# Attention, feed-forward and top-four mixture-of-experts layers fused over 256 rows

A Trainium2 kernel in Tile, and a series of changes to it. Each change is traced through the code, then its result is given.

The kernel runs 256 rows through attention branches, a gated feed-forward part, a second attention and pooling part, and a mixture of 32 experts. Weights stream from HBM into ring tiles by DMAs issued from SP; `over_rest` issues its weight DMAs from ScalarE. PE and SP follow program order under `manual_schedule`; the other engines are ordered by data dependencies, by slots that pass on when a tile's accessors are done, and by `issue_after`. In the expert part, `y` holds four PSUM banks that `y_init` opens with `x2m` and every later product adds to. Routing builds `pos` and `G`, a copy `placed` swaps the expert with the largest `cnt` into column `HOT`, and the loop gathers rows by one-hot matmuls, runs `hidden`, `turn` and a down projection, and combines into `y`.

## The inputs

The reference program's inputs, by name, type and shape:

~~~text
x: float32 [1, 256, 1024]
norm_mix_g: float32 [1, 1024]
w_in: float32 [1, 1024, 5136]
b_gate: float32 [1, 2, 1024]
w_alpha_up: float32 [1, 16, 256]
b_alpha: float32 [1, 256]
gla_norm_g: float32 [1, 512]
w_branch_sb: float32 [1, 512, 1024]
w_branch_gla: float32 [1, 512, 1024]
w_out: float32 [1, 1024, 1024]
norm_ffn_g: float32 [1, 1024]
w_ffn_in: float32 [1, 1024, 5632]
conv_w: float32 [1, 3, 2816]
conv_b: float32 [1, 2816]
w_ffn_out: float32 [1, 2816, 1024]
norm_final_g: float32 [1024]
positions_2: int32 [1, 256]
g_attn_norm_2: float32 [1, 1024]
w_in_2: float32 [1, 1024, 928]
w_pool_2: float32 [1, 4, 128, 128]
b_pool_2: float32 [1, 4, 128]
pool_scale_2: float32 [1, 512]
g_q_a_2: float32 [1, 256]
w_q_b_2: float32 [1, 256, 768]
g_kv_a_2: float32 [1, 128]
w_kv_b_2: float32 [1, 128, 1024]
g_out_pool_2: float32 [1, 512]
g_out_attn_2: float32 [1, 512]
w_out_2: float32 [1, 1024, 1024]
g_ffn_norm_2: float32 [1, 1024]
w_router_2: float32 [1, 1024, 32]
b_router_2: float32 [1, 32]
w_gate_up_2: float32 [1, 32, 1024, 2048]
b_gate_up_2: float32 [1, 32, 2048]
w_down_2: float32 [1, 32, 1024, 1024]
b_down_2: float32 [1, 32, 1024]
g_final_2: float32 [1024]
~~~

## The kernel

This version passes the check below. Parts that the changes do not touch are left out, as marked.

~~~python
from contextlib import ExitStack
import numpy as np
import concourse.bass as bass
import concourse.tile as tile
from concourse import mybir
F32 = mybir.dt.float32
F32R = mybir.dt.float32r
BF16 = mybir.dt.bfloat16
I32 = mybir.dt.int32
U32 = mybir.dt.uint32
AF = mybir.ActivationFunctionType
OP = mybir.AluOpType
AX = mybir.AxisListType
PSUM = bass.MemoryType.PSUM
PE = mybir.EngineType.PE
P = 128
T = 256
D = 1024
DC = 8
NF = 22
NE = 32
CAP = 64
EPS = 1e-6
NEG = -1.0e30
RING_A = 3
RING_B = 2
RING_X = 2
RING_C = 4
RING = RING_A + RING_B + RING_X + RING_C
HOT = 16
HOT_FROM = 4
HOT_TO = 30
QSCALE = 96.0 ** -0.5
ALPHA = 1.702
LIMIT = 7.0
VEC = {}
# ... lines 37 to 42 left out
NVEC = _n
CST = {}
# ... lines 45 to 49 left out
NCST = _n
# ... lines 51 to 63 left out
TWO_PI = 6.283185307179586
MAGIC = 12582912.0
PI_LO = 3.1415925
TWO_PI_PARTS = (6.28125, 0.0019350051879882812, 3.0199159795074593e-07)
W_IN_ORDER = (("gqk", 1536), ("gv", 2048), ("sbq", 0), ("sbk", 512), ("sbv", 1024), ("gr", 2560),
# ... lines 69 to 72 left out
    def put(name, v):
        (a, b), m = (CST[name], c) if name in CST else (CS1[name], c1)
        m[:, a:b] = v
# ... lines 76 to 155 left out
def build(nc, tc, a, out, dump=lambda name, ap: None, upto=99):
# ... lines 157 to 162 left out
    with ctx:
        enter = ctx.enter_context
        enter(tc.manual_schedule(engines={PE, mybir.EngineType.SP}))
        cp = enter(tc.tile_pool(name="cp", bufs=1))
        ring = [enter(tc.tile_pool(name="ra", bufs=RING_A))] * RING_A
        rx = enter(tc.tile_pool(name="rx", bufs=RING_X))
        aux = enter(tc.tile_pool(name="aux", bufs=4, space=PSUM))
        front = ExitStack()
        fenter = front.enter_context
        mmp = fenter(tc.tile_pool(name="mm", bufs=4, space=PSUM))
        hls = [fenter(tc.tile_pool(name="hl", side="right", bufs=2))] * 2
        fc = fenter(tc.tile_pool(name="fc", side="right", bufs=1))
        rs = fenter(tc.tile_pool(name="rs", side="right", bufs=1))
        phase = ExitStack()
        ctx.push(phase)
        def table(name, after=None):
            phase.close()
            with tc.issue_after(after.ins) if after else ExitStack():
                pre = tc.keep_in_program_order(nc.scalar.preload_act_table_set(name))
            phase.enter_context(tc.issue_after(pre.ins if hasattr(pre, "ins") else pre))
        LNEXP = "natural_log_exp_and_others"
        table(LNEXP)
        def load(pool, name, shape, ap, rows=P):
            t = pool.tile(shape, F32, name=name)
            nc.sync.dma_start(out=t if rows == P else t[0:rows, :], in_=ap)
            return t
        def ring_tile():
            ring.append(ring.pop(0))
            return ring[-1].tile([P, 4096], F32, name="w")
        def wload(ap, n=4096):
            t = ring_tile()
            nc.sync.dma_start(out=t[:, :n], in_=ap)
            return t
        who, who_at = {}, []
        def eload(i, t=None, cuts=(0, 4096)):
            if t is None:
                t = ring_tile()
            src = a["wexp"][i // 6, i % 6]
            if HOT_FROM <= i // 6 <= HOT_TO:
                if i // 6 not in who:
                    who.clear()
                    who[i // 6] = nc.values_load(who_at[0][0:1, i // 6:i // 6 + 1], engines=[mybir.EngineType.SP],
                                                 min_val=0, max_val=NE - 1)
                src = a["wexp"][bass.ds(who[i // 6], 1), i % 6].rearrange("o p n -> (o p) n")
            for p, q in zip(cuts, cuts[1:]):
                nc.sync.dma_start(out=t[:, p:q], in_=src[:, p:q])
            return t
        def bank(pool, name):
            return pool.tile([P, 512], F32, name=name)
        xs = ExitStack()
        hl0 = hls[0]
        hls.append(xs.enter_context(tc.tile_pool(name="hx", side="right", bufs=1)))
        def hl_tiles(shape, name=""):
            hls.append(hls.pop(0))
            return [hls[-1].tile(shape, F32R, name=name + n) for n in ("hi", "lo")]
        xhl = rx.tile([P, 4096], F32, name="w")
        halves = [xhl[:, i * 2048:(i + 1) * 2048].rearrange("p (k t) -> p k t", k=DC).bitcast(F32R) for i in range(2)]
        xsq = rx.tile([P, 4096], F32, name="w")
# ... lines 221 to 230 left out
        def vec(name, j=0, n=1):
            s = VEC[name][0]
            return vecs[:, s + j:s + j + n]
        def const(name):
            (s, e), t = (CST[name], cst) if name in CST else (CS1[name], cst1)
            return t[:, s:e]
        def const2(name):
            s, e = CS2[name]
            return cst2[:, s:e]
        ident = const2("ident")
        ones = cp.tile([P, P], F32, name="ones")
        nc.vector.memset(ones, 1.0)
        def rstd(ps, n, name, y=None):
            u = rs.tile([P, T], F32, name="rs_u")
            l = rs.tile([P, T], F32, name="rs_l")
            if y is None:
                y = rs.tile([P, T], F32, name=name)
# ... lines 248 to 255 left out
        def split(src, n, name=""):
            hi, lo = hl_tiles([P, n], name)
            act(hi, src, AF.Copy)
            vtt(lo, src, hi[:].bitcast(F32), op=OP.subtract)
            return hi, lo
        def split3(src, k, n):
            hi, lo = hl_tiles([P, 1024])
            hv = hi[:].rearrange("p (k n) -> p k n", k=k)
            lv = lo[:].rearrange("p (k n) -> p k n", k=k)
            act(hv, src, AF.Copy)
            vtt(lv, src, hv.bitcast(F32), op=OP.subtract)
            return hv, lv
        def unit_b(ps, hv, lv, xh, xl, nk, k0=0, k1=None, start=True):
            ks = range(k0, nk if k1 is None else k1)
            for k in ks:
                mm(ps, hv[:, k, :], xh[:, k, :], start=start and k == 0, stop=False, skip_group_check=True)
                mm(ps, hv[:, k, :], xl[:, k, :], start=False, stop=False, skip_group_check=True)
            for k in ks:
                mm(ps, lv[:, k, :], xh[:, k, :], start=False, stop=k == nk - 1, skip_group_check=True)
        def tile_b(w, nk, xh, xl, evac, units=4, late=0, cut=0):
            wv = w[:, :nk * units * 128].rearrange("p (k n) -> p k n", k=nk)
            per = 1024 // (nk * 128)
# ... lines 278 to 315 left out
        def run(gen):
            for _ in gen:
                pass
        def fill(gens, n):
            for _ in range(n):
                while gens:
                    try:
                        next(gens[0])
                        break
                    except StopIteration:
                        gens.pop(0)
        def colsum(sq, nk, ps, start=True, stop=True):
            for k in range(nk):
                mm(ps, ones, sq[:, k, :], start=start and k == 0, stop=stop and k == nk - 1, skip_group_check=True)
# ... lines 330 to 338 left out
        ap1 = ats.enter_context(tc.tile_pool(name="ap1", side="right", bufs=1))
        tp = ats.enter_context(tc.tile_pool(name="tp", side="right", bufs=2))
        cst = load(ap1, "cst", [P, NCST], a["cst"])
        nones = ap1.tile([P, P], F32R, name="nones")
        suf = ap1.tile([P, P], F32R, name="suf")
# ... lines 344 to 348 left out
        def s2():
            return ap1.tile([P, 512], F32, name="s2", bufs=3)
# ... lines 351 to 353 left out
        gqk = ap1.tile([P, 4, T], F32, name="gqk")
        gq, gk = gqk[:, 0:2, :], gqk[:, 2:4, :]
        vv = ap1.tile([P, 4, 512], F32, name="vv")
        gv, sbv = vv[:, 0:2, :], vv[:, 2:4, :]
        qk = ap1.tile([P, 8, T], F32, name="qk")
        sbq, sbk = qk[:, 0:4, :], qk[:, 4:8, :]
        gr = ap1.tile([P, 4, T], F32, name="gr")
        gates = ap1.tile([P, 16, T], F32, name="gates")
        r0 = rs.tile([P, T], F32, name="r")
        rcol = fc.tile([P, 2], F32, name="rcol")
        r0b = r0[:].unsqueeze(1).to_broadcast([P, 2, T])
        def ev_cols(dst, scale=None):
            def f(j, ps):
                o, i = dst[:, 2 * j:2 * j + 2, :], ps[:].rearrange("p (a t) -> p a t", a=2)
                if scale is None:
                    vtt(o, i, r0b, op=OP.mult)
                else:
                    stt(o, i, scale, r0b, op0=OP.mult, op1=OP.mult)
            return f
        def ev_gqk(j, ps):
            ev_cols((gq, gk)[j], (0.125, None)[j])(0, ps)
        def ev_rows(dst):
            def f(tt, ps):
                act(dst[:, tt, :], ps, AF.Copy, scale=rcol[:, tt:tt + 1])
            return f
        def later(f):
            yield from f()
# ... lines 381 to 388 left out
        wgs = tuple(ap1.tile([P, DC, 16], F32R, name=n) for n in ("wgh", "wgl"))
# ... lines 390 to 393 left out
        gaT = ap1.tile([16, T], F32, name="gaT")
# ... lines 395 to 417 left out
        ls = ap1.tile([P, 2, 256], F32, name="ls")
# ... lines 419 to 429 left out
        cums = ap1.tile([P, 2, 4, 64], F32, name="ls")
# ... lines 431 to 433 left out
        qdki = ap1.tile([P, 4, T], F32, name="qdki")
        qd, ki = qdki[:, 0:2, :], qdki[:, 2:4, :]
        ke = ap1.tile([P, 2, T], F32, name="ke")
        fl = lambda t: (t if isinstance(t, bass.AP) else t[:]).rearrange("p k t -> p (k t)")
        dec = ap1.tile([P, 2, 4], F32, name="dec")
# ... lines 439 to 450 left out
        gm = ap1.tile([P, 1, 128], I32, name="gm")
        nc.vector.tensor_copy(gm[:, 0, :], const("glamask"))
        attT = ap1.tile([P, 2, 4, 128], F32, name="attT")
# ... lines 454 to 467 left out
        ket = ap1.tile([P, 2, 2, 128], F32, name="ls")
# ... lines 469 to 484 left out
        S = ap1.tile([P, 3, 2, 128], F32, name="S")
# ... lines 486 to 504 left out
        og_s = ap1.tile([P, 2, 2, T], F32, name="gqk")
        gsq = ap1.tile([P, 2, 512], F32, name="attT")
# ... lines 507 to 514 left out
        gl = ap1.tile([P, 2, 512], F32, name="qdki")
# ... lines 516 to 521 left out
        bmask = ap1.tile([P, 128], BF16, name="bmask")
        nc.vector.tensor_copy(bmask, const("sbmask"))
        bid = fc.tile([P, 128], BF16, name="bid")
        nc.vector.tensor_copy(bid, ident)
        sh = ap1.tile([P, 4, T], F32R, name="sh")
        sl = ap1.tile([P, 4, T], F32R, name="sl")
        fill(fillers, 5)
        def sb_z(h):
# ... lines 530 to 537 left out
            l = tp.tile([P, 512], F32, name="t1")[:, :384]
            sp = tp.tile([P, 512], F32, name="t2")[:, :384]
# ... lines 540 to 543 left out
            parts = [ap1.tile([P, 384], F32R, name="sph", bufs=2), tp.tile([P, 512], F32R, name="t3")[:, :384]]
# ... lines 545 to 548 left out
        def sb_c(z, parts):
            for i, sp in enumerate(parts):
                mm(z[:, 0:256], suf, sp[:, 0:256], start=False, stop=False, skip_group_check=True)
                mm(z[:, 128:256], nones, sp[:, 256:384], start=False, stop=False, skip_group_check=True)
                mm(z[:, 256:384], suf, sp[:, 256:384], start=False, stop=i == 1, skip_group_check=True)
            w = tp.tile([P, 512], F32, name="t3")[:, :384]
            sb_step.append(act(w, z[:, :384], AF.Exp))
            return w
        def sb_o(h, w, ops):
            o = ops[(h % 2) * 64:(h % 2) * 64 + 64, 0:256]
            mm(o, sbv[:, 0, h * 64:(h + 1) * 64], w[:, 0:256], start=True, stop=False, skip_group_check=True)
            mm(o[:, 128:256], sbv[:, 1, h * 64:(h + 1) * 64], w[:, 256:384], start=False, stop=True,
               skip_group_check=True)
# ... lines 562 to 573 left out
        gh = ap1.tile([P, 4, T], F32R, name="gqk")
        glo = ap1.tile([P, 4, T], F32R, name="attT")
        def gla_gate(h):
            sg = s2()[:, 0:T]
            act(sg, gr[:, h, :], AF.Exp, scale=-1.0)
            nc.gpsimd.tensor_scalar(sg, sg, 1.0, None, op0=OP.add)
            nc.vector.reciprocal(sg, sg)
            nc.gpsimd.tensor_tensor(gr[:, h, :], gr[:, h, :], sg, op=OP.mult)
            o = gl[:, h % 2, (h // 2) * 256:(h // 2 + 1) * 256]
            stt(o, o, vec("gla_norm", h), gr[:, h, :], op0=OP.mult, op1=OP.mult)
            act(gh[:, h, :], o, AF.Copy)
            vtt(glo[:, h, :], o, gh[:, h, :].bitcast(F32), op=OP.subtract)
# ... lines 586 to 597 left out
        def branch_split(c2):
            return [split3(v[:, :, c2 * 256:(c2 + 1) * 256], 4, 256) for v in wv[::-1]][::-1]
        first = branch_split(0)
        table("silu_and_others")
        posi = ap1.tile([P, T], I32, name="posi")
        nc.sync.dma_start(out=posi, in_=a["pos"].to_broadcast([P, T]))
        rope = const("rope")
        cs = fc.tile([P, T], F32, name="cs")
# ... lines 606 to 620 left out
        bg2 = fc.tile([P, 16], F32, name="bg2")
        vts(bg2, vec("b_gate", 0, 16), 0.5, None, op0=OP.mult)
        dump("ogla", gh.bitcast(F32))
        yh = ap1.tile([P, DC, T], F32R, name="vv")
        yl = ap1.tile([P, DC, T], F32R, name="qk")
        for c2 in range(4):
# ... lines 627 to 634 left out
            ya = tp.tile([P, 512], F32, name="t1")
            yb = tp.tile([P, 512], F32, name="t2")
# ... lines 637 to 647 left out
        xq = tp.tile([P, 2, T], F32, name="t1")
        def ev_out(t0):
            def f(j, ps):
# ... lines 651 to 653 left out
                q = tp.tile([P, 2, T], F32, name="t3")
# ... lines 655 to 670 left out
        def ffn_split(w, i, done=()):
            v = w[:].rearrange("p (k n) -> p k n", k=DC)
            return tuple(zip(*[*done, *[split3(v[:, :, (2 * i + s) * 128:(2 * i + s + 1) * 128], DC, 128)
                                        for s in range(len(done), 2)]]))
# ... lines 675 to 684 left out
        ring.extend([enter(tc.tile_pool(name="rb", side="left", bufs=RING_B))] * RING_B)
        tp = xs.enter_context(tc.tile_pool(name="fp", side="right", bufs=2))
        table("gelu_apprx_tanh_and_others")
        acc = [bank(aux, "aux") for _ in range(4)]
        apad = [tp.tile([P, T + 2], F32, name="apad%d" % i, bufs=1) for i in range(2)]
# ... lines 690 to 692 left out
        def ffn_pair(j, hv, lv):
# ... lines 694 to 698 left out
            g = tp.tile([P, T], F32, name="ffg")
            vtt(g, ps[:, T:2 * T], rf, op=OP.mult)
            b = tp.tile([P, T], F32, name="ffb")
# ... lines 702 to 706 left out
            hi = tp.tile([P, T], F32R, name="ffh", bufs=4)
            lo = tp.tile([P, T], F32R, name="ffl", bufs=4)
# ... lines 709 to 711 left out
        def ffn_out(k, hv, lv, cs=range(8), first=False, last=False):
            hi, lo = actq[k]
            for c in cs:
                o = acc[c // 2][:, (c % 2) * T:(c % 2 + 1) * T]
                w1 = hv[:, c * 128:(c + 1) * 128]
                w2 = lv[:, c * 128:(c + 1) * 128]
                mm(o, w1, hi, start=first and c % 2 == 0, stop=False, skip_group_check=True)
                mm(o, w1, lo, start=False, stop=False, skip_group_check=True)
                mm(o, w2, hi, start=False, stop=last, skip_group_check=True)
# ... lines 721 to 745 left out
        bX = enter(tc.tile_pool(name="bX", side="left", bufs=1))
        bx = ExitStack()
        b2x = bx.enter_context(tc.tile_pool(name="b2x", side="left", bufs=1))
        X = bX.tile([P, DC, T], F32, name="X")
        vh = b2x.tile([P, DC, T], F32R, name="vh")
        vl = b2x.tile([P, DC, T], F32R, name="vl")
        gfa = fc.tile([P, DC], F32, name="gfa")
# ... lines 753 to 761 left out
        for c2 in range(4):
            q = tp.tile([P, 2, 2, T], F32, name="nsq", bufs=2)
# ... lines 764 to 767 left out
            for i in range(2):
                q_ = tp.tile([P, T], F32, name=("ffh", "ffl")[i], bufs=4)
                vtt(q_, q[:, i, 0, :], q[:, i, 1, :], op=OP.add)
                sums.append(q_)
        y12 = b2x.tile([P, 2, T], F32, name="y12")
        r1, r12 = y12[:, 0, :], y12[:, 1, :]
        r12b = r12.unsqueeze(1).to_broadcast([P, 2, T])
        def norms():
# ... lines 776 to 779 left out
            u12 = tp.tile([P, 2, T], F32, name="u12", bufs=1)
            l12 = tp.tile([P, 2, T], F32, name="l12", bufs=1)
# ... lines 782 to 794 left out
        def ev_qkv(j, ps):
            if j == 0:
                vtt(qkv["qkl"][:, 0:2, :], ps[:].rearrange("p (a t) -> p a t", a=2), r12b, op=OP.mult)
            else:
                vtt(qkv["qkl"][:, 2, :], ps[:, 0:T], r12, op=OP.mult)
                vtt(qkv["kr"], ps[0:64, T:2 * T], r12[0:64, :], op=OP.mult)
# ... lines 801 to 807 left out
        b2 = front.enter_context(tc.tile_pool(name="b2", side="right", bufs=1))
        b3x = ExitStack()
        b3 = b3x.enter_context(tc.tile_pool(name="b3", side="right", bufs=1))
# ... lines 811 to 817 left out
        qkl = qkv["qkl"] = b3.tile([P, 3, T], F32, name="qkl")
        krd = b3.tile([P, T], F32, name="kr")
        kr = qkv["kr"] = krd[0:64, :]
        run(head)
        upad = b2.tile([P, 4, T + 16], F32, name="pa")
        nc.gpsimd.memset(upad[:, :, 0:16], 0.0)
        def ev_u(j, ps):
            vtt(upad[:, 2 * j:2 * j + 2, 16:], ps[:].rearrange("p (a t) -> p a t", a=2), r12b, op=OP.mult)
        ufill = [tile_b(w2s[1], DC, vh, vl, ev_u)]
        fill(ufill, 1)
        q2 = b3.tile([P, 3, T], F32, name="diff")
# ... lines 829 to 832 left out
        ra = rb = b3.tile([P, 2, T], F32, name="pt")
# ... lines 834 to 851 left out
        q4 = b2x.tile([P, 8, T], F32, name="vh")
        k4 = b2x.tile([P, 8, T], F32, name="vl")
        for i in range(2):
            nc.vector.tensor_copy(k4[64:128, 4 * i:4 * i + 4, :], krd[64:128, :].unsqueeze(1).to_broadcast([64, 4, T]))
        V = b3.tile([P, 2, 512], F32, name="V")
# ... lines 857 to 878 left out
        sA = b2.tile([P, 4, T + 16], F32, name="pb")
        sB = b3.tile([P, 4, T + 16], F32, name="pc")
        W = T + 16
# ... lines 882 to 886 left out
        tmp = b3.tile([P, 4, 16], F32, name="ptmp")
        diff = b3.tile([P, 4, T], F32, name="diff")
        yp = b3.tile([P, 4, T], F32, name="pc")
# ... lines 890 to 895 left out
        q3 = b2.tile([P, 4, T], F32, name="pb")
        mh = b2.tile([P, DC, T], F32R, name="wq")
        ml = [b2.tile([P, 4, T], F32R, name=n) for n in ("wkv", "pa")]
        def pool_mix():
            for p in range(2):
                ps = bank(mmp, "mm")
                for i in range(2):
                    g = 2 * p + i
                    mm(ps[:, i * T:(i + 1) * T], wpool[:, g, :], diff[:, g, :], start=True, stop=True)
                for i in range(2):
                    g = 2 * p + i
                    vts(yp[:, g, :], ps[:, i * T:(i + 1) * T], vec("b_pool", g), vec("pool_scale", g),
                        op0=OP.add, op1=OP.mult)
                act(q3[:, 2 * p:2 * p + 2, :], yp[:, 2 * p:2 * p + 2, :], AF.Square)
            dump("yp", yp)
            yield
            ps = bank(mmp, "mm")
            colsum(q3, 4, ps[:, 0:T])
            r = rstd(ps[:, 0:T], 512, "r")
            for c in range(4):
                stt(yp[:, c, :], yp[:, c, :], vec("out_pool", c), r, op0=OP.mult, op1=OP.mult)
                if c % 2 == 1:
                    act(mh[:, c - 1:c + 1, :], yp[:, c - 1:c + 1, :], AF.Copy)
                    vtt(ml[0][:, c - 1:c + 1, :], yp[:, c - 1:c + 1, :], mh[:, c - 1:c + 1, :].bitcast(F32), op=OP.subtract)
            yield
        bmla = b3.tile([P, 128], BF16, name="bmla")
        nc.vector.tensor_copy(bmla, const("mlamask"))
        prt = {}
        def mla_s(h):
# ... lines 925 to 929 left out
            mx = b3.tile([P, 2], F32, name="mx", bufs=3)
# ... lines 931 to 933 left out
            if h % 2 == 0:
                prt[0] = b3.tile([P, 2, 384], F32, name=("qkl", "diff")[(h // 2) % 2])
            pr = prt[0][:, h % 2, :]
            sm = b3.tile([P, 2], F32, name="sm", bufs=3)
# ... lines 938 to 943 left out
        def mla_t(h, pr):
            ps = bank(mmp, "mm")
            for i in range(3):
                nc.tensor.transpose(ps[:, i * 128:(i + 1) * 128], pr[:, i * 128:(i + 1) * 128], ident)
            pt = b3.tile([P, 384], F32, name=("pt", "wpool")[h % 2])
            nc.scalar.copy(pt, ps[:, 0:384])
            return pt
# ... lines 951 to 963 left out
        def heads():
            prs, pts = {}, {}
            for i in range(8 + 4):
                if i < 8:
                    prs[i] = mla_s(i)
                    prs_done[0] = i == 7
                    yield
                if 0 <= i - 2 < 8:
                    pts[i - 2] = mla_t(i - 2, prs.pop(i - 2))
                    yield
                if i >= 4 and i % 2 == 0:
                    mla_o((i - 4) // 2, [pts.pop(i - 4), pts.pop(i - 3)])
                    yield
        yb = [[bank(aux, "aux") for _ in range(2)] for _ in range(2)]
        def out_part(half, ys, first):
            for k in range(4):
                kc = 4 * half + k
                hi, lo = split(wo2[half][:, k * 1024:(k + 1) * 1024], 1024)
                for tt in range(2):
                    s_ = slice(tt * 128, (tt + 1) * 128)
                    for nh in range(2):
                        n_ = slice(nh * 512, (nh + 1) * 512)
                        for part in range(3):
                            mm(ys[tt][nh], ml[half][:, k, s_] if part == 1 else mh[:, kc, s_], (hi, hi, lo)[part][:, n_],
                               start=first and k == 0 and part == 0, stop=k == 3 and part == 2, skip_group_check=True)
                    yield
        def residual():
            for tt in range(2):
                for c in range(DC):
                    mm(yb[tt][c // 4][:, (c % 4) * 128:(c % 4 + 1) * 128], X[:, c, tt * 128:(tt + 1) * 128], ident,
                       start=c % 4 == 0, stop=False, skip_group_check=True)
                yield
        pm_ = pool_mix()
        hd = heads()
# ... lines 998 to 1000 left out
        for step, _ in enumerate(hd):
# ... lines 1002 to 1006 left out
            if prs_done[0] and len(wexp) < RING - RING_C - 1:
                bx.close()
                ring[:0] = [enter(tc.tile_pool(name="rc", side="left", bufs=1))]
                wexp.append(eload(len(wexp)))
            if step >= 14:
                fill(outp, 1)
        b3x.close()
        ring[:0] = [enter(tc.tile_pool(name="re", side="left", bufs=1))]
        wexp.append(eload(len(wexp)))
        fill(outp, 99)
        wexp.append(eload(len(wexp)))
        x2m = bX.tile([P, 2, D], F32, name="X")
        x2 = x2m
        for tt in range(2):
            for nh in range(2):
                nc.scalar.copy(x2[:, tt, nh * 512:(nh + 1) * 512], yb[tt][nh])
        ya = [[bank(aux, "aux") for _ in range(2)] for _ in range(2)]
        op1 = out_part(1, ya, True)
        for _ in range(3):
            next(op1)
        sta = bank(mmp, "mm")
        for tt in range(2):
            for c in range(4):
                mm(sta[:, tt:tt + 1], q3[:, c, tt * 128:(tt + 1) * 128], ones[:, 0:1], start=c == 0, stop=c == 3)
        run(op1)
        wexp.append(eload(len(wexp)))
        rt_ = b2.tile([P, 2], F32, name="rt_")
        ssq = bX.tile([P, 2, 2], F32, name="ssq")
        vts(rt_, sta[:, 0:2], 1.0 / 512, EPS, op0=OP.mult, op1=OP.add)
        act(rt_, rt_, AF.Ln)
        act(rt_, rt_, AF.Exp, scale=-0.5)
        for tt in range(2):
            for nh in range(2):
                n_ = slice(nh * 512, (nh + 1) * 512)
                stt(x2m[:, tt, n_], ya[tt][nh], rt_[:, tt:tt + 1], x2[:, tt, n_], op0=OP.mult, op1=OP.add)
                act(q3[:, 2 * tt:2 * tt + 2, :].rearrange("p a t -> p (a t)"), x2m[:, tt, n_], AF.Square,
                    accum_out=ssq[:, tt, nh:nh + 1])
        dump("x2", x2m)
        front.close()
        ring[:0] = [enter(tc.tile_pool(name="rd", side="left", bufs=RING_C - 2))] * (RING_C - 2)
        mo = enter(tc.tile_pool(name="mo", side="right", bufs=1))
        rt = ExitStack()
        rp = rt.enter_context(tc.tile_pool(name="rp", side="right", bufs=1))
        pgu = enter(tc.tile_pool(name="pgu", bufs=1, space=PSUM))
        pg = enter(tc.tile_pool(name="pg", bufs=2, space=PSUM))
# ... lines 1052 to 1056 left out
        rm, tr_u, tr_l = (mo.tile([P, 2], F32, name=n) for n in ("rm", "tr_u", "tr_l"))
# ... lines 1058 to 1063 left out
        vts(tr_l, tr_l, -0.5, 1.5, op0=OP.mult, op1=OP.add)
        vtt(rm, rm, tr_l, op=OP.mult)
        hT = mo.tile([P, 2, DC, 128], F32, name="xl")
        banks = [bank(pg, "tr"), bank(pg, "tr"), bank(pgu, "g"), bank(pgu, "u")]
        for tt in range(2):
            for nh in range(2):
                ps = banks[2 * tt + nh]
                for j in range(4):
                    nc.tensor.transpose(ps[:, j * 128:(j + 1) * 128],
                                        x2m[:, tt, nh * 512 + j * 128:nh * 512 + (j + 1) * 128], ident)
                o = hT[:, tt, 4 * nh:4 * nh + 4, :].rearrange("p a b -> p (a b)")
                (nc.scalar.copy if nh == 0 else nc.vector.tensor_copy)(o, ps)
        y = [[bank(aux, "aux") for _ in range(2)] for _ in range(2)]
        def y_init(tt, nh):
            mm(y[tt][nh], ident, x2m[:, tt, nh * 512:(nh + 1) * 512], start=True, stop=False, skip_group_check=True)
        lt = bank(pg, "tr")
        for tt in range(2):
# ... lines 1081 to 1083 left out
                   skip_group_check=True)
        lts = rp.tile([P, T], F32, name="lts")
        nc.vector.tensor_copy(lts, lt[:, 0:T])
        lps = bank(pg, "tr")
        for tt in range(2):
            mm(lps[:, tt * NE:(tt + 1) * NE], lts[:, tt * 128:(tt + 1) * 128], const2("sel"), start=True, stop=True)
        y_init(0, 0)
        y_init(0, 1)
        lg = rp.tile([P, 2, NE], F32, name="lg")
        mx = rp.tile([P, 2, 8], F32, name="rmx")
        ix = rp.tile([P, 2, 8], U32, name="rix")
        ixf = rp.tile([P, 2, 4], F32, name="rixf")
        g4 = rp.tile([P, 2, 4], F32, name="g4")
        gs = rp.tile([P, 2], F32, name="gs")
        for tt in range(2):
            stt(lg[:, tt, :], lps[:, tt * NE:(tt + 1) * NE], rm[:, tt:tt + 1], br, op0=OP.mult, op1=OP.add)
            nc.vector.max(mx[:, tt, :], lg[:, tt, :])
            nc.vector.max_index(ix[:, tt, :], mx[:, tt, :], lg[:, tt, :])
        dump("lg", lg)
        nc.vector.tensor_copy(ixf, ix[:, :, 0:4])
        oh = rp.tile([P, 8, NE], F32, name="roh")
        og = rp.tile([P, 8, NE], F32, name="rog")
        flat8 = lambda t: t[:].rearrange("p a b -> p (a b)").unsqueeze(2).to_broadcast([P, 8, NE])
        vtt(oh, const2("iota32").unsqueeze(1).to_broadcast([P, 8, NE]), flat8(ixf), op=OP.is_equal)
        M = rp.tile([P, 2, NE], F32, name="M")
        G = mo.tile([P, 2, NE], F32, name="G")
        nc.vector.tensor_reduce(M, oh[:].rearrange("p (t k) e -> p t e k", t=2), axis=AX.X, op=OP.add)
        xn = [mo.tile([P, 2, D], F32R, name=n) for n in ("xh", "xl")]
        for tt in range(2):
            act(xn[0][:, tt, :], x2m[:, tt, :], AF.Copy, scale=rm[:, tt:tt + 1])
        ps = bank(pgu, "g")
        uex = const2("uex")
# ... lines 1116 to 1122 left out
        pos = mo.tile([P, 2, NE], F32, name="pos1")
        stt(pos[:].rearrange("p a e -> p (a e)"), ps[:, 0:64], 1.0, M[:].rearrange("p a e -> p (a e)"),
            op0=OP.add, op1=OP.mult)
        iota = const2("iota")
        def onehots(es, scale, name, block=0, pool=None, ts=nc.gpsimd.tensor_scalar, pos=None):
            pos = placed if pos is None else pos
            t = (pool or wk).tile([P, 2, len(es) * CAP], F32 if scale else F32R, name=name)
            for i, e in enumerate(es):
                for tt in range(2):
                    o, r = t[:, tt, i * CAP:(i + 1) * CAP], iota[:, block * CAP:(block + 1) * CAP]
                    if scale:
                        ts(o, r, pos[:, tt, e:e + 1], scale(e, tt), op0=OP.is_equal, op1=OP.mult)
                    else:
                        made[0] = ts(o, r, pos[:, tt, e:e + 1], None, op0=OP.is_equal)
            return t
        def gcol(e, tt):
            return placed[:, 5 + tt, e:e + 1]
        def gcol_own(e, tt):
            return G[:, tt, e:e + 1]
        made = [None]
        first_oh = onehots([0, 1], None, "oh", pool=mo, ts=vts, pos=pos)
        room_x = bX.tile([P, 2 * D], F32, name="X")
        rooms = {"xg": room_x[:, 0:D], "ds": room_x[:, D:2 * D]}
        xg = rooms["xg"].rearrange("p (k n) -> p k n", k=DC)
        rest_of = ExitStack()
        after = made[0].ins
        first_ps = [bank(pg, "tr") for _ in range(2)]
        def rows_lo(tt):
            with tc.issue_after(after):
                return stt(xn[1][:, tt, :], x2m[:, tt, :], rm[:, tt:tt + 1], xn[0][:, tt, :].bitcast(F32),
                           op0=OP.mult, op1=OP.subtract)
        def first_gather(part, tt, b):
            for j in range(4):
                c = b * 4 + j
                mm(first_ps[b][:, j * 128:(j + 1) * 128], xn[part][:, tt, c * 128:(c + 1) * 128], first_oh[:, tt, :],
                   start=part == 0 and j == 0 and tt == 0, stop=part == 1 and j == 3 and tt == 1, skip_group_check=True)
        def first_evac(b):
            cs_ = slice(b * 4, b * 4 + 4)
            with tc.issue_after(after):
                return vtt(xg[:, cs_, :], first_ps[b][:].rearrange("p (a b) -> p a b", a=4),
                           gf2[:, cs_].unsqueeze(2).to_broadcast([P, 4, 128]), op=OP.mult)
        for b in range(2):
            for tt in range(2):
                first_gather(0, tt, b)
        after = rows_lo(0).ins
        for b in range(2):
            first_gather(1, 0, b)
        after = rows_lo(1).ins
        for b in range(2):
            first_gather(1, 1, b)
            evac1 = first_evac(b)
        bgu = mo.tile([P, 2, 512], F32R, name="bgu")
        bgf = bgu[:].rearrange("p a n -> p (a n)")
        act(bgf, bgs, AF.Copy)
        rest_of.enter_context(tc.issue_after(evac1.ins))
        vtt(bgf[64:128, :], bgs[64:128, :], bgf[64:128, :].bitcast(F32), op=OP.subtract)
        for tt in range(2):
            vts(g4[:, tt, :], mx[:, tt, 0:4], mx[:, tt, 0:1], None, op0=OP.subtract)
            act(g4[:, tt, :], g4[:, tt, :], AF.Exp, accum_out=gs[:, tt:tt + 1])
        nc.vector.reciprocal(gs, gs)
        vtt(g4, g4, gs[:].unsqueeze(2).to_broadcast([P, 2, 4]), op=OP.mult)
        vtt(og, oh, flat8(g4), op=OP.mult)
        nc.vector.tensor_reduce(G, og[:].rearrange("p (t k) e -> p t e k", t=2), axis=AX.X, op=OP.add)
        cnt = rp.tile([P, NE], F32, name="cnt")
        cm = rp.tile([P, 8], F32, name="cm")
        ci = rp.tile([P, 8], U32, name="ci")
        cif = rp.tile([P, 1], F32, name="cif")
        em = rp.tile([P, 1, NE], F32, name="em")
        emi = rp.tile([P, 1, NE], I32, name="emi")
        stt(cnt, tot[:, 0:32], 1.0, const2("swap"), op0=OP.add, op1=OP.mult)
        nc.vector.max(cm, cnt)
        nc.vector.max_index(ci, cm, cnt)
        nc.vector.tensor_copy(cif, ci[:, 0:1])
        vts(em[:, 0, :], const2("iota32"), cif[:, 0:1], None, op0=OP.is_equal)
        nc.vector.tensor_copy(emi, em)
        tabx = rp.tile([P, 1024], F32, name="bgs")
        tab, tabm = (tabx[:, i * 512:i * 512 + 7 * NE].rearrange("p (a e) -> p a e", e=NE) for i in range(2))
        nc.scalar.copy(tab[:, 0:2, :], pos)
        nc.scalar.copy(tab[:, 2:4, :], const2("selb").rearrange("p (a e) -> p a e", a=2))
        nc.scalar.copy(tab[:, 4, :], const2("iota32"))
        nc.scalar.copy(tab[:, 5:7, :], G)
        tabs = rp.tile([P, 7], F32, name="tabs")
        placed = mo.tile([P, 7, NE], F32, name="placed")
        nc.vector.tensor_copy(placed, tab)
        vtt(tabm, tab, em[:].to_broadcast([P, 7, NE]), op=OP.mult)
        nc.vector.tensor_reduce(tabs, tabm, axis=AX.X, op=OP.add)
        nc.vector.copy_predicated(placed, emi[:].to_broadcast([P, 7, NE]), tab[:, :, HOT:HOT + 1].to_broadcast([P, 7, NE]))
        nc.vector.tensor_copy(placed[:, :, HOT], tabs)
        selb = mo.tile([P, 2, NE], F32R, name="selb")
        nc.vector.tensor_copy(selb, placed[:, 2:4, :])
        idp = mo.tile([1, NE], I32, name="idp")
        nc.vector.tensor_copy(idp, placed[0:1, 4, :])
        who_at.append(idp)
        cf = rp.tile([1, 3, NE], F32, name="cf")
        over = rp.tile([1, 8], F32, name="over")
        word = mo.tile([1, 8], I32, name="word")
        for b in range(3):
            stt(cf[:, b, :], tot[0:1, 0:32], float((b + 1) * CAP), const2("pow2")[0:1, :], op0=OP.is_gt, op1=OP.mult)
        vtt(em[0:1, 0, :], em[0:1, 0, :], cf[:, 0, :], op=OP.mult)
        vtt(cf[:, 0, :], cf[:, 0, :], em[0:1, 0, :], op=OP.subtract)
        nc.vector.tensor_reduce(over[:, 0:6], cf[:].rearrange("p b (h e) -> p (b h) e", h=2), axis=AX.X, op=OP.add)
        nc.vector.tensor_reduce(over[:, 6:7], over[:, 0:6], axis=AX.X, op=OP.add)
        nc.vector.tensor_copy(over[:, 7:8], over[:, 6:7])
        nc.vector.tensor_copy(word, over)
        rest_of.close()
        rt.close()
        wk = enter(tc.tile_pool(name="wk", side="right", bufs=1))
        def gather(xg, oh, n, part):
            per = 512 // n
            ps = bank(pg, "tr")
            for j in range(per):
                c = part * per + j
                for i in range(4):
                    mm(ps[:, j * n:(j + 1) * n], xn[i // 2][:, i % 2, c * 128:(c + 1) * 128], oh[:, i % 2, :],
                       start=i == 0, stop=i == 3)
            cs_ = slice(part * per, (part + 1) * per)
            vtt(xg[:, cs_, :], ps[:].rearrange("p (a b) -> p a b", a=per),
                gf2[:, cs_].unsqueeze(2).to_broadcast([P, per, n]), op=OP.mult)
        def scatter(og, ot):
            ops = bank(pg, "tr")
            for tt in range(2):
                nc.tensor.transpose(ops[:, tt * 128:(tt + 1) * 128], og[:, tt, :], ident)
            nc.scalar.copy(ot, ops[:, 0:T])
        def picked(sel):
            t = wk.tile([P, 2 * CAP], F32R, name="pick", bufs=2)
            nc.gpsimd.tensor_copy(t[:].rearrange("p (a n) -> p a n", a=2), sel.to_broadcast([P, 2, CAP]))
            return t
        def hidden(e, xg, wg, wu, um, late=False, own=False):
            gu = [bank(pgu, "g"), bank(pgu, "u")]
            pick = picked(const2("selb").rearrange("p (a e) -> p a e", a=2)[:, :, e:e + 1] if own or late else selb[:, :, e:e + 1])
            for i, ws in enumerate((wg, wu)):
                if not late:
                    mm(gu[i], pick, bgu[:, i, :], start=True, stop=False, skip_group_check=True)
                for k in range(DC):
                    if late and k == DC - 1:
                        mm(gu[i], pick, bgu[:, i, :], start=False, stop=False, skip_group_check=True)
                    for hf in range(2):
                        mm(gu[i][hf * 64:hf * 64 + 64, :], xg[:, k, :],
                           ws[k // 4][:, (k % 4) * D + hf * 512:(k % 4) * D + (hf + 1) * 512],
                           start=late and k == 0, stop=k == DC - 1, skip_group_check=True)
                t = wk.tile([P, 512], F32, name="sg")
                if i == 0:
                    vts(um, gu[0], LIMIT, None, op0=OP.min)
                    act(t, um, AF.Sigmoid, scale=ALPHA)
                    vtt(um, um, t, op=OP.mult)
                else:
                    vts(t, gu[1], LIMIT, -LIMIT, op0=OP.min, op1=OP.max)
                    stt(um, t, 1.0, um, op0=OP.add, op1=OP.mult)
        def turn(um, at=None):
            ps = bank(pg, "tr")
            for j in range(4):
                nc.tensor.transpose(ps[:, j * 128:(j + 1) * 128], um[:, j * 128:(j + 1) * 128], ident)
            if at is None:
                at = wk.tile([P, 4, 2, CAP], F32, name="sg")
            nc.scalar.copy(at[:], ps[:].rearrange("p (a b c) -> p a b c", a=4, b=2))
            return at
        def down(at, wd):
            ps = bank(pg, "tr")
            for k in range(DC):
                for dh in range(2):
                    mm(ps[dh * 64:dh * 64 + 64, :], at[:, k % 4, k // 4, :],
                       wd[k // 4][:, (k % 4) * D + dh * 512:(k % 4) * D + (dh + 1) * 512],
                       start=k == 0, stop=k == DC - 1, skip_group_check=True)
            return ps
        def down_half(at, wdh):
            ps = bank(pg, "tr")
            for k in range(DC):
                for c in range(2):
                    mm(ps[c * 64:c * 64 + 64, 0:256], at[:, k % 4, k // 4, :],
                       wdh[:, k * 512 + c * 256:k * 512 + (c + 1) * 256], start=k == 0, stop=k == DC - 1,
                       skip_group_check=True)
            return ps
        def over_if(e, block):
            w = words[2 * (block - 1) + e // 16]
            return tc.If(((w >> (e % 16)) & 1) > 0, preferred_fallthrough_block=False)
        def over_hidden(e, wg, wu, room, block, own=False):
            xg_ = room[:, 0:512].rearrange("p (k n) -> p k n", k=DC)
            gather(xg_, onehots([e], None, "oh1", block, pos=pos if own else None), CAP, 0)
            hidden(e, xg_, wg, wu, room[:, 512:1024], own=own)
        def over_down(e, wd, room, block, own=False):
            ot_, um_ = room[:, 0:T], room[:, 512:1024]
            scatter(onehots([e, e], gcol_own if own else gcol, "og", block, pos=pos if own else None), ot_)
# ... lines 1305 to 1315 left out
            for tt in range(2):
                for dh in range(2):
                    r_ = slice(dh * 64, dh * 64 + 64)
                    mm(y[tt][dh], ot_[r_, tt * 128:(tt + 1) * 128], um_[r_, :], start=False, stop=False,
                       skip_group_check=True)
        def over_rest(e, wx, room, block):
            with over_if(e, block):
                for i in range(4):
                    nc.scalar.dma_start(out=wx[i], in_=a["wexp"][e, i])
                over_hidden(e, wx[0:2], wx[2:4], room, block, own=True)
                for i in range(2):
                    nc.scalar.dma_start(out=wx[i], in_=a["wexp"][e, 4 + i])
                over_down(e, wx[0:2], room, block, own=True)
        def combine(ot, ds, tt, rows=slice(0, 128), halves=(0, 1)):
            for dh in halves:
                mm(y[tt][dh], ot[rows, tt * 128:(tt + 1) * 128], ds[rows, dh * 512:(dh + 1) * 512], start=False,
                   stop=False, skip_group_check=True)
        def xg_tile():
            return rooms["xg"].rearrange("p (k n) -> p k n", k=DC)
        def ot_tile():
            return wk.tile([P, T], F32, name="ot", bufs=2)
        bdn = rooms["ds"]
        nc.sync.dma_start(out=bdn[0:NE, :], in_=a["bdn"])
        gt = ot_tile()
        ot = ot_tile()
        pend = None
        LAST = 6 * NE - 8
        for e in range(NE - 2):
            while len(wexp) < 6 * e + 6:
                wexp.append(eload(len(wexp)))
            wg, wu, wd = (wexp[6 * e + 2 * i:6 * e + 2 * i + 2] for i in range(3))
            odd = e % 2
            um = wk.tile([P, 512], F32, name="um")
            if odd:
                oh = onehots([e + 1, e + 2], None, "oh", pool=mo)
            hidden(e, xg[:, :, odd * CAP:(odd + 1) * CAP], wg, wu, um,
                   late=e == 0)
            if e == 0:
                ps = bank(pg, "tr")
                for tt in range(2):
                    nc.tensor.transpose(ps[0:NE, tt * 128:(tt + 1) * 128], G[:, tt, :], ident)
                nc.scalar.copy(gt[0:NE, :], ps[0:NE, 0:T])
                scatter(onehots([0, 1], gcol, "og"), ot)
                for tt in range(2):
                    if tt:
                        at = turn(um)
                    for nh in range(2):
                        mm(y[tt][nh], gt[0:NE, tt * 128:(tt + 1) * 128], bdn[0:NE, nh * 512:(nh + 1) * 512], start=False, stop=False,
                           skip_group_check=True)
            if odd:
                while len(wexp) < min(6 * e + 4 + RING, LAST):
                    wexp.append(eload(len(wexp)))
            if e and not odd:
                combine(*pend, 0)
                at = turn(um)
                combine(*pend, 1)
                if e == HOT:
                    over_hidden(e, wg, wu, rooms["ds"], 1)
                    over_down(e, wd, rooms["ds"], 1)
                    at = turn(um)
# ... lines 1376 to 1398 left out
        um = wk.tile([P, 512], F32, name="um")
# ... lines 1400 to 1410 left out
        um = wk.tile([P, 512], F32, name="um")
# ... lines 1412 to 1429 left out
        ss = mo.tile([P, 2, 2], F32, name="ss")
        junk = wk.tile([P, 512], F32, name="um")
# ... lines 1432 to 1443 left out
        u, b, r, l = (mo.tile([P, 2], F32, name=n) for n in ("fin_u", "fin_b", "fin_r", "fin_l"))
# ... lines 1445 to 1460 left out
def kernel(**inputs):
# ... lines 1462 to 1465 left out
    a = {k: nc.dram_tensor("in_" + k, v.shape, mybir.dt.from_np(v.dtype), kind="ExternalInput").ap()
         for k, v in arrays.items()}
    out = nc.dram_tensor("out_0", (1, T, D), F32, kind="ExternalOutput").ap()
# ... lines 1469 to 1473 left out
~~~

## The check

Each version is built for the chip and then run in the instruction-level simulator with its race detector on. The run must end, and the outputs must be finite and agree with the reference within bounds. A version can fail by a data race (a PSUM bank conflict among them), a semaphore race, a deadlock, NaN or inf, wrong values, a read of memory that it has not written, or a refusal by the build. The simulator fills memory that was never written with NaN and refuses most reads of bytes that still belong to an earlier tile. Tile gives a tile its slot at its first write; tiles of one tag take their slots in the order in which the code first writes them, while other ready work may be reordered; a deadlock over slots is found when the kernel is built.

## Change 1, to the kernel above

~~~diff
--- before.py
+++ after.py
@@ -1084,10 +1084,10 @@
                    skip_group_check=True)
         lts = rp.tile([P, T], F32, name="lts")
         nc.vector.tensor_copy(lts, lt[:, 0:T])
+        y_init(0, 0)
         lps = bank(pg, "tr")
         for tt in range(2):
             mm(lps[:, tt * NE:(tt + 1) * NE], lts[:, tt * 128:(tt + 1) * 128], const2("sel"), start=True, stop=True)
-        y_init(0, 0)
         y_init(0, 1)
         lg = rp.tile([P, 2, NE], F32, name="lg")
         mx = rp.tile([P, 2, 8], F32, name="rmx")
@@ -1145,37 +1145,28 @@
         rooms = {"xg": room_x[:, 0:D], "ds": room_x[:, D:2 * D]}
         xg = rooms["xg"].rearrange("p (k n) -> p k n", k=DC)
         rest_of = ExitStack()
-        after = made[0].ins
+        rest_of.enter_context(tc.issue_after(made[0].ins))
+        for tt in range(2):
+            stt(xn[1][:, tt, :], x2m[:, tt, :], rm[:, tt:tt + 1], xn[0][:, tt, :].bitcast(F32), op0=OP.mult, op1=OP.subtract)
         first_ps = [bank(pg, "tr") for _ in range(2)]
-        def rows_lo(tt):
-            with tc.issue_after(after):
-                return stt(xn[1][:, tt, :], x2m[:, tt, :], rm[:, tt:tt + 1], xn[0][:, tt, :].bitcast(F32),
-                           op0=OP.mult, op1=OP.subtract)
-        def first_gather(part, tt, b):
-            for j in range(4):
-                c = b * 4 + j
-                mm(first_ps[b][:, j * 128:(j + 1) * 128], xn[part][:, tt, c * 128:(c + 1) * 128], first_oh[:, tt, :],
-                   start=part == 0 and j == 0 and tt == 0, stop=part == 1 and j == 3 and tt == 1, skip_group_check=True)
-        def first_evac(b):
-            cs_ = slice(b * 4, b * 4 + 4)
-            with tc.issue_after(after):
-                return vtt(xg[:, cs_, :], first_ps[b][:].rearrange("p (a b) -> p a b", a=4),
-                           gf2[:, cs_].unsqueeze(2).to_broadcast([P, 4, 128]), op=OP.mult)
-        for b in range(2):
-            for tt in range(2):
-                first_gather(0, tt, b)
-        after = rows_lo(0).ins
-        for b in range(2):
-            first_gather(1, 0, b)
-        after = rows_lo(1).ins
-        for b in range(2):
-            first_gather(1, 1, b)
-            evac1 = first_evac(b)
+        for part in range(2):
+            for b in range(2):
+                for j in range(4):
+                    c = b * 4 + j
+                    for tt in range(2):
+                        mm(first_ps[b][:, j * 128:(j + 1) * 128], xn[part][:, tt, c * 128:(c + 1) * 128],
+                           first_oh[:, tt, :], start=part == 0 and j == 0 and tt == 0,
+                           stop=part == 1 and j == 3 and tt == 1, skip_group_check=True)
+                if part:
+                    cs_ = slice(b * 4, b * 4 + 4)
+                    evac1 = vtt(xg[:, cs_, :], first_ps[b][:].rearrange("p (a b) -> p a b", a=4),
+                                gf2[:, cs_].unsqueeze(2).to_broadcast([P, 4, 128]), op=OP.mult)
+        rest_of.close()
         bgu = mo.tile([P, 2, 512], F32R, name="bgu")
         bgf = bgu[:].rearrange("p a n -> p (a n)")
         act(bgf, bgs, AF.Copy)
         rest_of.enter_context(tc.issue_after(evac1.ins))
-        vtt(bgf[64:128, :], bgs[64:128, :], bgf[64:128, :].bitcast(F32), op=OP.subtract)
+        nc.gpsimd.tensor_tensor(bgf[64:128, :], bgs[64:128, :], bgf[64:128, :].bitcast(F32), op=OP.subtract)
         for tt in range(2):
             vts(g4[:, tt, :], mx[:, tt, 0:4], mx[:, tt, 0:1], None, op0=OP.subtract)
             act(g4[:, tt, :], g4[:, tt, :], AF.Exp, accum_out=gs[:, tt:tt + 1])
@@ -1197,10 +1188,10 @@
         nc.vector.tensor_copy(emi, em)
         tabx = rp.tile([P, 1024], F32, name="bgs")
         tab, tabm = (tabx[:, i * 512:i * 512 + 7 * NE].rearrange("p (a e) -> p a e", e=NE) for i in range(2))
-        nc.scalar.copy(tab[:, 0:2, :], pos)
-        nc.scalar.copy(tab[:, 2:4, :], const2("selb").rearrange("p (a e) -> p a e", a=2))
-        nc.scalar.copy(tab[:, 4, :], const2("iota32"))
-        nc.scalar.copy(tab[:, 5:7, :], G)
+        nc.gpsimd.tensor_copy(tab[:, 0:2, :], pos)
+        nc.gpsimd.tensor_copy(tab[:, 2:4, :], const2("selb").rearrange("p (a e) -> p a e", a=2))
+        nc.gpsimd.tensor_copy(tab[:, 4, :], const2("iota32"))
+        nc.gpsimd.tensor_copy(tab[:, 5:7, :], G)
         tabs = rp.tile([P, 7], F32, name="tabs")
         placed = mo.tile([P, 7, NE], F32, name="placed")
         nc.vector.tensor_copy(placed, tab)
~~~

The change moves `y_init(0, 0)` ahead of the `lps` matmuls, regroups the first gather and its evacuation into plain loops under one `issue_after`, and moves the `bgf` subtract and the `tab` copies to GpSimd. Two things are to be checked: whether each `first_ps` bank is opened once and read only when complete, and whether `tabx` takes the `bgs` slot only after the last read of `bgs`.

The flag `start=part == 0 and j == 0 and tt == 0` is true for one of the 16 matmuls of each bank: 4 values of `j`, 2 of `tt`, 2 of `part`. PE issues them in program order and completes them in that order. The opener clears the written-bits of its whole bank, so the first product in each 128-column slice overwrites and the next three add. The evacuation of bank `b` stands after its eight `part == 1` matmuls. Those need both halves of `xn[1]`, so both `stt` reads of `x2m` finish before `xg` is written into the `X` slot that `x2m` held. Each bank is opened once and read complete.

`bgs` is read by `act(bgf, bgs, AF.Copy)` and by the GpSimd subtract, which waits for that copy because it also reads `bgf`. `tabx` is first written by `nc.gpsimd.tensor_copy(tab[:, 0:2, :], pos)`, and the one `bgs` slot of `rp` passes on only after both reads. Neither reader needs `tab`, so the wait ends. All GpSimd operands lie in SBUF.

Verdict: it passes the check.

Result: the version passed the check.

## Change 2, to the kernel above

~~~diff
--- before.py
+++ after.py
@@ -1087,7 +1087,6 @@
         lps = bank(pg, "tr")
         for tt in range(2):
             mm(lps[:, tt * NE:(tt + 1) * NE], lts[:, tt * 128:(tt + 1) * 128], const2("sel"), start=True, stop=True)
-        y_init(0, 0)
         y_init(0, 1)
         lg = rp.tile([P, 2, NE], F32, name="lg")
         mx = rp.tile([P, 2, 8], F32, name="rmx")
~~~

The change removes the call `y_init(0, 0)`, leaving `y_init(0, 1)` in its place after the `lps` matmuls. Two things are to be checked: whether the first matmul into `y[0][0]` opens its bank before any with `start=False` adds there, and whether the `x2m` rows for that quarter of the output still enter the sum.

`aux` has four slots, and before `y` they held the four `ya` banks, which `out_part(1, ya, True)` filled over 128 partitions and 512 columns. Of the printed matmuls into `y`, those of `y_init` carry `start=True` and the others carry `start=False`. With the call gone, the printed matmul that reaches `y[0][0]` first is in the `e == 0` block: `mm(y[tt][nh], gt[0:NE, ...], bdn[0:NE, ...], start=False, ...)` with `tt` and `nh` 0. No opener has cleared the bank, so the bits that the `ya` matmuls set still stand. The Trainium skill's page "PSUM — Partial Sum Buffer" states that such a matmul adds where the bit is set. To add, it must read bytes that belong to the earlier `aux` tile, and the simulator refuses that read. A chip would add the stale `ya` sums and give wrong numbers.

In the printed lines, `x2m[:, 0, 0:512]` entered the sum only through `y_init(0, 0)`. Its loss is a second fault, but it would show only in the compared output, and the refused read in the `e == 0` block comes first.

Verdict: it reads memory that it has not written, or goes out of bounds.

Result: the version read memory that it had not written, or went out of bounds.

~~~text
RuntimeError: Attempt to read data for psum tensor aux_5403 (id: 137) accessed memory that's potentially conflicting with
  - aux_5252 (line 211, 
~~~

## Change 3, to the kernel above

~~~diff
--- before.py
+++ after.py
@@ -1147,9 +1147,10 @@
         rest_of = ExitStack()
         after = made[0].ins
         first_ps = [bank(pg, "tr") for _ in range(2)]
-        def rows_lo(tt):
+        def rows_lo(tt, b):
+            c_ = slice(b * 512, (b + 1) * 512)
             with tc.issue_after(after):
-                return stt(xn[1][:, tt, :], x2m[:, tt, :], rm[:, tt:tt + 1], xn[0][:, tt, :].bitcast(F32),
+                return stt(xn[1][:, tt, c_], x2m[:, tt, c_], rm[:, tt:tt + 1], xn[0][:, tt, c_].bitcast(F32),
                            op0=OP.mult, op1=OP.subtract)
         def first_gather(part, tt, b):
             for j in range(4):
@@ -1164,13 +1165,15 @@
         for b in range(2):
             for tt in range(2):
                 first_gather(0, tt, b)
-        after = rows_lo(0).ins
-        for b in range(2):
-            first_gather(1, 0, b)
-        after = rows_lo(1).ins
-        for b in range(2):
-            first_gather(1, 1, b)
-            evac1 = first_evac(b)
+        for tt in range(2):
+            after = rows_lo(tt, 0).ins
+            first_gather(1, tt, 0)
+        after = rows_lo(0, 1).ins
+        after = first_evac(0).ins
+        after = rows_lo(1, 1).ins
+        for tt in range(2):
+            first_gather(1, tt, 1)
+        evac1 = first_evac(1)
         bgu = mo.tile([P, 2, 512], F32R, name="bgu")
         bgf = bgu[:].rearrange("p a n -> p (a n)")
         act(bgf, bgs, AF.Copy)
~~~

The change splits `rows_lo` into column halves and reorders the low-part gathers so that bank 0 of `first_ps` is finished and evacuated before bank 1. Two things are to be checked: whether every `first_gather(1, tt, b)` reads only columns of `xn[1]` that an earlier `rows_lo(tt, b)` wrote, and whether the `issue_after` chain through `after` agrees with the program order of the PE.

`first_gather(1, tt, 0)` reads chunks 0 to 3 of `xn[1][:, tt, :]`, columns 0 to 511, and `rows_lo(tt, 0)` stands just before it. `first_gather(1, tt, 1)` reads columns 512 to 1023, which `rows_lo(0, 1)` and `rows_lo(1, 1)` write earlier. Every column read has its writer.

The VectorE chain through `after` ends with `rows_lo(0, 1)`, `first_evac(0)`, `rows_lo(1, 1)`, `first_evac(1)`. On PE, bank 0 is finished before the matmuls that need `rows_lo(1, 1)`, so PE order agrees with the chain.

What decides is a slot. `first_evac(0)` is the first write of `room_x`, named "X" in `bX`, which has `bufs=1`; `x2m` holds that slot. `x2m` is released only after its last reader, and `rows_lo(1, 1)` reads `x2m[:, 1, 512:1024]`. That reader is issued after `first_evac(0)`. So `first_evac(0)` waits for the slot, the slot for `rows_lo(1, 1)`, and `rows_lo(1, 1)` for `first_evac(0)`. Behind it, the `bgf` subtract waits for `evac1`, so `bgs` keeps its one slot and `tabx` cannot start. The build finds a deadlock.

Verdict: it deadlocks.

Result: the version deadlocked.

~~~text
DeadlockException: Deadlock detected!
Tile bgs_5533 (needed by I-5535, InstTensorCopy from kernel.py::1204) is waiting for a slot of tag 'bgs' (without tag= or offset=, a tile's tag is its name) of pool 'rp' (bufs=1); all of that tag's slots are held by bgs_5361.
Tile X_5469 (needed by I-5499, InstTensorTensor from kernel.py::1163) is waiting for a slot of tag 'X' (without tag= or offset=, a tile's tag is its name) of pool 'bX' (bufs=1); all of that tag's slots are held by X_5244.
If the tiles on a line above must be live at the same time, raise bufs= for their tag or give some of them another tag.
  line 1472, in kernel: with tile.TileContext(nc) as tc:
~~~

## Change 4, on top of change 1

~~~diff
--- before.py
+++ after.py
@@ -1238,19 +1238,18 @@
             t = wk.tile([P, 2 * CAP], F32R, name="pick", bufs=2)
             nc.gpsimd.tensor_copy(t[:].rearrange("p (a n) -> p a n", a=2), sel.to_broadcast([P, 2, CAP]))
             return t
-        def hidden(e, xg, wg, wu, um, late=False, own=False):
+        def hidden(e, xg, wg, wu, um, middle=None, own=False):
             gu = [bank(pgu, "g"), bank(pgu, "u")]
-            pick = picked(const2("selb").rearrange("p (a e) -> p a e", a=2)[:, :, e:e + 1] if own or late else selb[:, :, e:e + 1])
+            pick = picked(const2("selb").rearrange("p (a e) -> p a e", a=2)[:, :, e:e + 1] if own else selb[:, :, e:e + 1])
             for i, ws in enumerate((wg, wu)):
-                if not late:
-                    mm(gu[i], pick, bgu[:, i, :], start=True, stop=False, skip_group_check=True)
+                mm(gu[i], pick, bgu[:, i, :], start=True, stop=False, skip_group_check=True)
                 for k in range(DC):
-                    if late and k == DC - 1:
-                        mm(gu[i], pick, bgu[:, i, :], start=False, stop=False, skip_group_check=True)
+                    if middle and i == 0 and k == DC // 2:
+                        middle()
                     for hf in range(2):
                         mm(gu[i][hf * 64:hf * 64 + 64, :], xg[:, k, :],
                            ws[k // 4][:, (k % 4) * D + hf * 512:(k % 4) * D + (hf + 1) * 512],
-                           start=late and k == 0, stop=k == DC - 1, skip_group_check=True)
+                           start=False, stop=k == DC - 1, skip_group_check=True)
                 t = wk.tile([P, 512], F32, name="sg")
                 if i == 0:
                     vts(um, gu[0], LIMIT, None, op0=OP.min)
@@ -1328,6 +1327,9 @@
         bdn = rooms["ds"]
         nc.sync.dma_start(out=bdn[0:NE, :], in_=a["bdn"])
         gt = ot_tile()
+        oh = first_oh
+        xg = xg_tile()
+        gather(xg, oh, 2 * CAP, 0)
         ot = ot_tile()
         pend = None
         LAST = 6 * NE - 8
@@ -1340,7 +1342,7 @@
             if odd:
                 oh = onehots([e + 1, e + 2], None, "oh", pool=mo)
             hidden(e, xg[:, :, odd * CAP:(odd + 1) * CAP], wg, wu, um,
-                   late=e == 0)
+                   None if e else lambda: gather(xg, oh, 2 * CAP, 1))
             if e == 0:
                 ps = bank(pg, "tr")
                 for tt in range(2):
~~~

The change gathers `xg` again with `gather`, runs its second part through a `middle` callback inside `hidden`, and makes the bias matmul open both `gu` banks for every expert. Two things are to be checked: whether chunks 4 to 7 of `xg` are complete before `hidden` reads them, and whether column 0 of `selb` picks the bias rows that belong to expert 0.

With `n` = 128, `per` is 4, so `gather(xg, oh, 2 * CAP, 0)` writes chunks 0 to 3 before the loop and part 1 writes chunks 4 to 7. In `hidden` for expert 0, `middle()` is called at `i == 0` and `k == 4`, ahead of the first matmul that reads `xg[:, 4, :]`; that matmul waits for the VectorE write. The callback uses a `tr` bank, so its `start` leaves `gu[0]` open. `first_oh` keeps the one `oh` slot of `mo` until expert 1 writes the next `oh`. All eight chunks are complete when read, and for every expert the bias matmul with `start=True` opens all 128 partitions and 512 columns.

`selb` copies rows 2 and 3 of `placed`, which is `tab` with column `HOT` (16) and the column marked by `emi` exchanged, the same mask for all seven rows. The version it starts from gathers expert 0 by `pos`, scatters it by column 0 of `placed` and loads `a["wexp"]` at index 0; its passing output shows column 0 unexchanged. Rows 2 and 3 there equal `const2("selb")`, so the bias is expert 0's.

Verdict: it passes the check.

Result: the version passed the check.

## Change 5, to the kernel above

~~~diff
--- before.py
+++ after.py
@@ -1259,7 +1259,7 @@
                     for hf in range(2):
                         mm(gu[i][hf * 64:hf * 64 + 64, :], xg[:, k, :],
                            ws[k // 4][:, (k % 4) * D + hf * 512:(k % 4) * D + (hf + 1) * 512],
-                           start=late and k == 0, stop=k == DC - 1, skip_group_check=True)
+                           start=False, stop=k == DC - 1, skip_group_check=True)
                 t = wk.tile([P, 512], F32, name="sg")
                 if i == 0:
                     vts(um, gu[0], LIMIT, None, op0=OP.min)
@@ -1337,6 +1337,9 @@
         bdn = rooms["ds"]
         nc.sync.dma_start(out=bdn[0:NE, :], in_=a["bdn"])
         gt = ot_tile()
+        oh = first_oh
+        xg = xg_tile()
+        gather(xg, oh, 2 * CAP, 0)
         ot = ot_tile()
         pend = None
         LAST = 6 * NE - 8
@@ -1349,7 +1352,7 @@
             if odd:
                 oh = onehots([e + 1, e + 2], None, "oh", pool=mo)
             hidden(e, xg[:, :, odd * CAP:(odd + 1) * CAP], wg, wu, um,
-                   late=e == 0)
+                   None if e else lambda: gather(xg, oh, 2 * CAP, 1))
             if e == 0:
                 ps = bank(pg, "tr")
                 for tt in range(2):
~~~

The change sets `start=False` on the weight matmuls in `hidden`, adds a `gather` of part 0 before the expert loop, and passes a lambda in the position of `late` for expert 0. Two things are to be checked: whether some matmul opens each `gu` bank with `start=True` for expert 0, and whether all eight chunks of `xg` hold gathered rows when `hidden` reads them.

The sixth argument of `hidden` is still `late`, and for expert 0 it is now a lambda, which counts as true. `if not late:` therefore skips the bias matmul that has `start=True`. The bias matmul at `k == DC - 1` has `start=False`, and the diff makes all 16 weight matmuls of a bank `start=False` too. No matmul opens `gu[0]`. `pgu` has one slot for "g", last held by `ps = bank(pgu, "g")`, whose columns 0 to 63 were filled for `stt(pos...)`. Those written-bits still stand, so the first weight matmul, 64 rows by 512 columns, adds there. It reads bytes of the earlier "g" tile and the simulator refuses it. A chip would add the old counts to the gate sums without an error. Later experts pass `None`, so their bias matmul does open the bank.

`first_evac(0)` and `first_evac(1)` already filled chunks 0 to 3 and 4 to 7 of `xg`, and the added `gather` rewrites chunks 0 to 3 from the same `xn` and `first_oh`. The lambda is only tested, never called, yet all eight chunks hold rows. The fault is the unopened bank.

Verdict: it reads memory that it has not written, or goes out of bounds.

Result: the version read memory that it had not written, or went out of bounds.

~~~text
RuntimeError: Attempt to read data for psum tensor g_5585 (id: 148) accessed memory that's potentially conflicting with
  - g_5454 (line 211, 
~~~

## Change 6, to the kernel above

~~~diff
--- before.py
+++ after.py
@@ -991,7 +991,7 @@
             for tt in range(2):
                 for c in range(DC):
                     mm(yb[tt][c // 4][:, (c % 4) * 128:(c % 4 + 1) * 128], X[:, c, tt * 128:(tt + 1) * 128], ident,
-                       start=c % 4 == 0, stop=False, skip_group_check=True)
+                       start=c % 4 == 0, stop=False, is_transpose=True, skip_group_check=True)
                 yield
         pm_ = pool_mix()
         hd = heads()
@@ -1021,13 +1021,14 @@
             for nh in range(2):
                 nc.scalar.copy(x2[:, tt, nh * 512:(nh + 1) * 512], yb[tt][nh])
         ya = [[bank(aux, "aux") for _ in range(2)] for _ in range(2)]
+        nc.gpsimd.tensor_tensor(q3[:, 0:2, :], q3[:, 0:2, :], q3[:, 2:4, :], op=OP.add)
         op1 = out_part(1, ya, True)
         for _ in range(3):
             next(op1)
         sta = bank(mmp, "mm")
         for tt in range(2):
-            for c in range(4):
-                mm(sta[:, tt:tt + 1], q3[:, c, tt * 128:(tt + 1) * 128], ones[:, 0:1], start=c == 0, stop=c == 3)
+            for c in range(2):
+                mm(sta[:, tt:tt + 1], q3[:, c, tt * 128:(tt + 1) * 128], ones[:, 0:1], start=c == 0, stop=c == 1)
         run(op1)
         wexp.append(eload(len(wexp)))
         rt_ = b2.tile([P, 2], F32, name="rt_")
~~~

The change marks the `residual` matmuls `is_transpose=True` and adds the two halves of `q3` on GpSimd, so that `sta` sums two chunks instead of four. Two things are to be checked: whether `yb` holds the sum of the transposed `X` and the `out_part` products, and whether the in-place add on `q3` falls after the writes of all four chunks and before the `sta` matmuls.

`X` is an F32 tile, and for each `tt` the eight `residual` matmuls write four 128-column slices in each of two `yb` banks. `start=c % 4 == 0` clears a bank at its first slice, so the other three find clear bits and overwrite. With `X` stationary and `ident` moving, either mode delivers the transpose of `X`. The Trainium skill's page "PSUM — Partial Sum Buffer" reports that a two-byte transpose leaves its bits unset but an fp32 transpose sets them. All 512 columns thus end with values and bits as a plain identity matmul leaves them, and `out_part` matmuls with `start=False` add to them. `yb` holds the sum.

Between the new add and the `sta` loop stand only three `next(op1)` steps, which write split tiles and `ya` banks, never `q3`. Every `q3` write that `sta` depends on is therefore traced before the add, and the add waits for it. Chunks 0 and 1 become 0 plus 2 and 1 plus 3. The `sta` matmuls wait for the add, open at `c == 0`, stop at `c == 1`, and sum all four chunks; the later `Square` into `q3` waits for them.

Verdict: it passes the check.

Result: the version passed the check.

## Change 7, on top of change 1

~~~diff
--- before.py
+++ after.py
@@ -1188,10 +1188,10 @@
         nc.vector.tensor_copy(emi, em)
         tabx = rp.tile([P, 1024], F32, name="bgs")
         tab, tabm = (tabx[:, i * 512:i * 512 + 7 * NE].rearrange("p (a e) -> p a e", e=NE) for i in range(2))
-        nc.gpsimd.tensor_copy(tab[:, 0:2, :], pos)
-        nc.gpsimd.tensor_copy(tab[:, 2:4, :], const2("selb").rearrange("p (a e) -> p a e", a=2))
-        nc.gpsimd.tensor_copy(tab[:, 4, :], const2("iota32"))
-        nc.gpsimd.tensor_copy(tab[:, 5:7, :], G)
+        nc.scalar.copy(tab[:, 0:2, :], pos)
+        nc.scalar.copy(tab[:, 2:4, :], const2("selb").rearrange("p (a e) -> p a e", a=2))
+        nc.scalar.copy(tab[:, 4, :], const2("iota32"))
+        nc.scalar.copy(tab[:, 5:7, :], G)
         tabs = rp.tile([P, 7], F32, name="tabs")
         placed = mo.tile([P, 7, NE], F32, name="placed")
         nc.vector.tensor_copy(placed, tab)
~~~

The change moves the four copies that fill `tab` from GpSimd to ScalarE and leaves the `bgf` subtract on GpSimd. Two things are to be checked: whether the first write of `tabx` waits until the GpSimd subtract has finished reading `bgs`, whose slot it takes, and whether all seven rows of `tab` are written before `placed` and `tabm` are computed from them.

`tabx` is a tile named "bgs" in `rp`, which has `bufs=1`, so its first write needs the slot of `bgs`. The slot passes on when every accessor of `bgs` is done, among them its two readers: the ScalarE `act(bgf, bgs, AF.Copy)` and the GpSimd subtract on partitions 64 to 127. The first write is now `nc.scalar.copy(tab[:, 0:2, :], pos)`. It cannot be placed ahead of `act(bgf, bgs, AF.Copy)` on ScalarE, since the slot needs that read first. While it waits, the subtract needs only `bgs` and the finished `bgf`, nothing later on ScalarE. The wait ends, and no byte of `bgs` is overwritten before its last read.

The four copies fill rows 0:2, 2:4, 4 and 5:7, which is 2 + 2 + 1 + 2 = 7 rows of 32, or 224 elements; `tabm` starts at element 512 of the same tile. `nc.vector.tensor_copy(placed, tab)` and the multiply into `tabm` read all seven rows, so VectorE waits for all four copies. The last copy needs `G`, whose chain through `og`, `g4` and `mx` never reads `tab`.

Verdict: it passes the check.

Result: the version passed the check.

## Change 8, to the kernel above

~~~diff
--- before.py
+++ after.py
@@ -1084,6 +1084,7 @@
                    skip_group_check=True)
         lts = rp.tile([P, T], F32, name="lts")
         nc.vector.tensor_copy(lts, lt[:, 0:T])
+        y_init(0, 0)
         lps = bank(pg, "tr")
         for tt in range(2):
             mm(lps[:, tt * NE:(tt + 1) * NE], lts[:, tt * 128:(tt + 1) * 128], const2("sel"), start=True, stop=True)
~~~

The change adds a call `y_init(0, 0)` before the `lps` matmuls and keeps the existing call after them. Two things are to be checked: whether `y[0][0]` holds `x2m` exactly once after both calls, and whether the bank of `y[0][0]` is free of its earlier `aux` tile when the PE, in program order, reaches the added call.

`y_init` issues one matmul of `ident` by `x2m[:, tt, nh * 512:(nh + 1) * 512]` with `start=True`. Under the change `y[0][0]` receives it twice, and between the two calls PE writes only `lps`, which is a bank of `pg`. The Trainium skill's page "PSUM — Partial Sum Buffer" states that a matmul with the first-of-group flag clears the written-bits of its bank and overwrites its output. The second call therefore replaces 512 columns on 128 partitions with the same values and adds nothing. `y[0][0]` holds `x2m` once, with all its bits set for the `start=False` matmuls that follow.

The four `aux` slots were last held by the four `ya` banks, and the printed reads of those are the four `stt(x2m[:, tt, n_], ya[tt][nh], ...)` calls. Ahead of the added call, PE has issued the transposes of all four quarters of `x2m`, and each of them waits for its `stt`. So the `ya` banks are already read when PE reaches the call. The added matmul needs neither `lts` nor `lps`, and PE goes on.

Verdict: it passes the check.

Result: the version passed the check.
